# A change to a kernel

A Trainium2 kernel in raw Bass. Each change is traced through the code before it is run; then its result is given, and at the end why.

## The inputs

From the reference program:

~~~python
D_MODEL = 1024
BATCH = 1
SEQ = 2048
DEPTH = 1
DEC_BATCH = 8
DEC_SEQ = 1
PAST_LEN = 4096
PAGE_SIZE = 128
HEAD_DIM = 64
Q_BLOCK = 128
EPS = 1e-6
NEG_INF = -1e30
SCALE = HEAD_DIM ** -0.5
F32 = jnp.float32
A_WINDOWS = (128, 512, 2048)
A_DILATIONS = (1, 4, 16)
A_HPG = 2
A_HEADS = A_HPG * len(A_WINDOWS)
A_WIDTH = A_HEADS * HEAD_DIM
B_HEADS = 4
B_WIDTH = B_HEADS * HEAD_DIM
FGATE_BIAS0 = 8.0
C_HEADS = 6
C_INNER = C_HEADS * HEAD_DIM
C_GROUPS = 2
C_STATE = 128
C_CONV = 4
C_CONV_DIM = C_INNER + 2 * C_GROUPS * C_STATE
C_CHUNK = 128
MIX_WIDTH = A_WIDTH + B_WIDTH + C_INNER
D_FF = 2816
FFN_CONV = 3
REL_BUCKETS = 32
REL_MAX_DIST = 2048
IN_SIZES = (A_WIDTH, A_WIDTH, A_WIDTH, B_WIDTH, B_WIDTH, B_WIDTH, B_HEADS, C_INNER, C_CONV_DIM, C_HEADS)
IN_COLS = sum(IN_SIZES)
IN_SPLITS = tuple(int(s) for s in np.cumsum(IN_SIZES)[:-1])
kernel_name = "hybrid_dilated_fox_ssd_decoder_step"
~~~

The reference program's inputs, by name, type and shape:

~~~text
x_prompt: float32 [1, 2048, 1024]
x_sample: float32 [8, 1, 1024]
cache_win0: float32 [1, 8, 128, 2, 2, 64]
cache_win1: float32 [1, 8, 512, 2, 2, 64]
cache_win2: float32 [1, 8, 2048, 2, 2, 64]
cache_fox_kv: float32 [1, 320, 128, 2, 4, 64]
cache_fox_logf: float32 [1, 320, 128, 4]
state_ssm: float32 [1, 8, 6, 64, 128]
state_ssm_conv: float32 [1, 8, 3, 896]
state_ffn_conv: float32 [1, 8, 2, 2816]
page_table: int32 [8, 32]
rel_bias: float32 [32, 6]
ln_mix_w: float32 [1, 1024]
w_in: float32 [1, 1024, 3210]
fox_fgate_b: float32 [1, 4]
ssm_conv_w: float32 [1, 4, 896]
ssm_conv_b: float32 [1, 896]
ssm_dt_bias: float32 [1, 6]
ssm_A_log: float32 [1, 6]
ssm_D: float32 [1, 6]
ssm_norm_w: float32 [1, 384]
w_out: float32 [1, 1024, 1024]
ln_ffn_w: float32 [1, 1024]
w_up: float32 [1, 1024, 5632]
ffn_conv_w: float32 [1, 3, 2816]
ffn_conv_b: float32 [1, 2816]
w_down: float32 [1, 2816, 1024]
final_norm_w: float32 [1024]
~~~

## The kernel

This version passes the check below. Parts that the changes do not touch are left out, as marked.

~~~python
from contextlib import ExitStack, contextmanager
import numpy as np
import concourse.bass as bass
from concourse import mybir
F32 = mybir.dt.float32
F32R = mybir.dt.float32r
BF16 = mybir.dt.bfloat16
I32 = mybir.dt.int32
ALU = mybir.AluOpType
ACT = mybir.ActivationFunctionType
AX = mybir.AxisListType
P = 128
D_MODEL = 1024
KT = D_MODEL // P
SEQ = 2048
DEC = 8
TILES = SEQ // P
# ... lines 18 to 22 left out
EPS = 1e-6
# ... lines 24 to 38 left out
FF_TILES = D_FF // P
# ... lines 40 to 49 left out
    def __init__(self, sem):
        self.sem, self.base, self.n = sem, 0, 0
# ... lines 52 to 54 left out
    def link(self, eng, ins):
        self.mark(ins)
        eng.wait_ge(self.sem, self.base + self.n)
    @contextmanager
    def loop(self, i, trips, per_trip):
        base = self.base + self.n
        self.base, self.n = i * per_trip + base, 0
        yield
        assert self.n == per_trip, (self.n, per_trip)
        self.base, self.n = base + trips * per_trip, 0
def over_tiles(eng, body, steps=None, per_pair=0):
# ... lines 66 to 79 left out
    return bass.AP(tensor=ap_tensor, offset=offset, ap=[[0, parts]] + dims)
class Beside:
    def __init__(self, steps):
        self.steps = steps
        self.next_slot = next(steps, None)
# ... lines 85 to 88 left out
    H = B_HEADS
    QB = 512
    AUG = 4
    blocks = [(h, q) for h in range(H) for q in range(4)]
    NBLK = len(blocks)
    size = [4 * (q + 1) for _, q in blocks]
    first = [sum(size[:b]) for b in range(NBLK + 1)]
# ... lines 96 to 126 left out
    RING = 11
# ... lines 128 to 132 left out
        def sb(name, shape, dt=F32):
            return ctx.enter_context(nc.sbuf_tensor(f"fp_{name}", shape, dt))
        def ps(name, shape):
            return ctx.enter_context(nc.psum_tensor(f"fp_{name}", shape, F32))
        def sem(name):
            return ctx.enter_context(nc.semaphore(f"fp_{name}"))
# ... lines 139 to 160 left out
        index = sb("index", [P, 2], I32)
# ... lines 162 to 212 left out
        stored = [sem("stored0"), sem("stored1")]
# ... lines 214 to 370 left out
            def sums(a):
                b, x = divmod(a, 2)
                v.wait_ge(p_ready, a + 1)
                if x == 0:
                    if b:
                        v.wait_ge(o_done, b)
                    v.tensor_scalar(p_row[:], extra[0:DEC, 0], consts[0:DEC, IDENT, b:b + 1], None, ALU.mult
                                    ).then_inc(own_ready, 1)
                    dve.link(v, v.reduce_sum(den_dec[:, b], p_dec[:, 0], AX.X))
                    dve.link(v, v.tensor_tensor(den_dec[0:1, b], den_dec[0:1, b], extra[0:1, 0], ALU.add))
                else:
                    v.reduce_sum(den_part[:], p_dec[:, 1], AX.X)
                    dve.link(v, v.tensor_tensor(den_dec[:, b], den_dec[:, b], extra[:, 1], ALU.mult))
                    dve.link(v, v.tensor_tensor(den_dec[:, b], den_dec[:, b], den_part[:], ALU.add))
# ... lines 385 to 748 left out
    H = C_HEADS
    HG = H // C_GROUPS
    with ExitStack() as ctx:
        def sb(name, shape, dt=F32):
            return ctx.enter_context(nc.sbuf_tensor(name, shape, dt))
        def sem(name):
            return ctx.enter_context(nc.semaphore(name))
# ... lines 756 to 807 left out
        y_ps = x_ps
# ... lines 809 to 817 left out
        setup, gates_a, gates_mm, gates_tmp, gates_exp, diag_ready = (sem(f"sp_{n}") for n in (
            "setup", "gates_a", "gates_mm", "gates_tmp", "gates_exp", "diag_ready"))
        landed = [sem("sp_landed0"), sem("sp_landed1")]
        stored = [sem("sp_stored0"), sem("sp_stored1")]
# ... lines 822 to 1257 left out
            def convolve(c, half):
                if c == 0:
                    pe.wait_ge(diag_ready, 1)
                pe.wait_ge(in_ready, 2 * c + half + 1)
                pe.wait_ge(halo_ready, c + 1)
                if half and c >= 1:
                    pe.wait_ge(cb_ready, c)
                for k in range(*((4, CT) if half else (XT, 4))):
                    at = conv_ps[:, k * P:(k + 1) * P]
                    pe.matmul(at, diag[:, k, C_CONV], consts[:, ONES], start=True, stop=False)
                    for j in range(C_CONV):
                        last = pe.matmul(at, diag[:, k, j], xT[:, c % 2, k, j:j + P], start=False,
                                         stop=(j == C_CONV - 1))
                last.then_inc(conv_done, 1)
# ... lines 1272 to 1362 left out
def newton(v, dve, rstd, mean, root, tmp):
    dve.link(v, v.reciprocal(rstd, root))
    dve.link(v, v.tensor_tensor(tmp, rstd, rstd, ALU.mult))
    dve.link(v, v.tensor_tensor(tmp, tmp, mean, ALU.mult))
    dve.link(v, v.tensor_scalar(tmp, tmp, -0.5, 1.5, ALU.mult, ALU.add))
    return v.tensor_tensor(rstd, rstd, tmp, ALU.mult)
def over_pipeline(eng, body, steps=None, per=0):
# ... lines 1370 to 1381 left out
def out_project(nc, ma, mb, mc, x_d, w_d, consts_d, norm_w_d, lnw_d, x2_d, h2_d):
    H2 = 2 * GROUPS
    with ExitStack() as ctx:
        def sb(name, shape, dt=F32):
            return ctx.enter_context(nc.sbuf_tensor(f"op_{name}", shape, dt))
        def ps(name, shape):
            return ctx.enter_context(nc.psum_tensor(f"op_{name}_ps", shape, F32))
        def sem(name):
            return ctx.enter_context(nc.semaphore(f"op_{name}"))
# ... lines 1391 to 1400 left out
        part = sb("part", [P, ALL_TILES, 2])
# ... lines 1402 to 1411 left out
        x2 = sb("x2", [P, 2, D_MODEL])
        xn = sb("xn", [P, D_MODEL])
        h2 = sb("h2", [P, 2, KT, P])
        sq = sb("sq", [P, 2])
        root = sb("root", [P, 2])
        rstd = sb("rstd", [P, 2])
        tmp = sb("tmp", [P, 2])
# ... lines 1419 to 1421 left out
        setup, shares_exp, factors, c_mean, c_rooted = (sem(n) for n in (
            "setup", "shares_exp", "factors", "c_mean", "c_rooted"))
# ... lines 1424 to 1433 left out
        squared = sem("squared")
        mean_ready = sem("mean_ready")
        rooted = sem("rooted")
# ... lines 1437 to 1467 left out
            def body(t, slot, use, first, last):
                if not last:
                    sp.wait_ge(m_turned, t + 1)
                    load(t + 1, 1 - slot)
                    sp.wait_ge(x2_ready, t + 1)
                    load_x(t + 1, 1 - slot)
# ... lines 1474 to 1529 left out
            def body(t, slot, use, first, last):
                if not last:
                    split(t + 1, 1 - slot)
                if not first:
                    norm(t - 1, 1 - slot)
                    store(t - 1, 1 - slot)
# ... lines 1536 to 1543 left out
        def _(v):
# ... lines 1545 to 1578 left out
            def residual(t, slot):
# ... lines 1580 to 1589 left out
                v.wait_ge(mean_ready, t + 1)
                v.wait_ge(rooted, t + 2)
# ... lines 1592 to 1601 left out
            def body(t, slot, use, first, last):
                if not last:
                    split(t + 1, 1 - slot)
                if not first:
                    use_now[0] = use - 1 if slot == 0 else use
                    residual(t - 1, 1 - slot)
                    weigh(t - 1, 1 - slot)
# ... lines 1609 to 1613 left out
        def _(pe):
            pe.sem_inc(turned, 1)
            pe.sem_inc(mm_done, 1)
# ... lines 1617 to 1630 left out
            def body(t, slot, use, first, last):
# ... lines 1632 to 1634 left out
                if not first:
                    pe.wait_ge(x2_ready, t)
                if first:
# ... lines 1638 to 1640 left out
                for b, k in order:
                    cs = slice(b * 512, (b + 1) * 512)
                    if first and b == 0:
                        pe.wait_ge(w_ready, k + 1)
                    pe.matmul(acc_ps[:, slot, b], m_hi[:, slot, k], w_hi[:, k, cs], start=(k == 0), stop=False)
                    pe.matmul(acc_ps[:, slot, b], m_hi[:, slot, k], w_lo[:, k, cs], start=False, stop=False)
                    mm = pe.matmul(acc_ps[:, slot, b], m_lo[:, slot, k], w_hi[:, k, cs], start=False,
                                   stop=(k == KT - 1))
                mm.then_inc(mm_done, 1)
                if not first:
# ... lines 1651 to 1676 stand in the diff
        up_raw = sb("up_raw", [P, 2, KT, 2 * P])
        up_hi = sb("up_hi", [P, 2, KT, 2 * P], F32R)
        up_lo = sb("up_lo", [P, 2, KT, 2 * P], F32R)
        dn_raw = sb("dn_raw", [P, 2, D_MODEL])
        dn_hi = sb("dn_hi", [P, 2, D_MODEL], F32R)
        dn_lo = sb("dn_lo", [P, 2, D_MODEL], F32R)
        small = sb("small", [P, 2, FFN_CONV + 1 + HALO * DEC])
        gate = sb("gate", [P, 2, HALO + NT])
        conv = sb("conv", [P, W])
# ... lines 1686 to 1701 stand in the diff
        dn_landed = [sem(f"dn_landed{k}") for k in range(2)]
        up_hi_ready, up_ready = sem("up_hi_ready"), sem("up_ready")
        dn_hi_ready, dn_ready = sem("dn_hi_ready"), sem("dn_ready")
        gated = sem("gated")
        gate_ready = sem("gate_ready")
# ... lines 1707 to 1856 stand in the diff
                        dve.link(v, v.tensor_scalar(conv[:, ws:w], before[0], taps[0], tap_b, ALU.mult, ALU.add))
                    for k in range(1, FFN_CONV):
# ... lines 1859 to 1954 stand in the diff
        def sb(name, shape, dt=F32):
            return ctx.enter_context(nc.sbuf_tensor(f"dd_{name}", shape, dt))
        def ps(name, shape):
            return ctx.enter_context(nc.psum_tensor(f"dd_{name}_ps", shape, F32))
        def sem(name):
            return ctx.enter_context(nc.semaphore(f"dd_{name}"))
        ones = sb("ones", [P, P])
# ... lines 1962 to 1979 left out
        den_mm, weighed, o_mm, done, stored = (sem(n) for n in ("den_mm", "weighed", "o_mm", "done", "stored"))
# ... lines 1981 to 1983 left out
        def _(sp):
# ... lines 1985 to 1992 left out
            sp.wait_ge(done, 1)
            for g in range(GROUPS):
                sp.dma_start(ma[0:DEC, g * P:(g + 1) * P].rearrange("(a b) c -> a b c", a=1), row[:, g]
                             ).then_inc(stored, 16)
                sp.dma_start(ma[0:DEC, A_WIDTH + 4 * g:A_WIDTH + 4 * g + 4].rearrange("(a b) c -> a b c", a=1),
                             stat[:, g]).then_inc(stored, 16)
            sp.wait_ge(stored, 32 * GROUPS)
# ... lines 2000 to 2069 left out
def ssd_decode(nc, pb, consts_d, conv_rows_d, conv_state_d, heads_d, gates, state_d, bounce_d,
               s_ssm_d, s_conv_d, mc):
    H = C_HEADS
    XT = C_INNER // P
    NCV = C_CONV - 1
    with ExitStack() as ctx:
        def sb(name, shape, dt=F32):
            return ctx.enter_context(nc.sbuf_tensor(f"sd_{name}", shape, dt))
        def ps(name, shape):
            return ctx.enter_context(nc.psum_tensor(f"sd_{name}_ps", shape, F32))
        def sem(name):
            return ctx.enter_context(nc.semaphore(f"sd_{name}"))
# ... lines 2082 to 2086 left out
        conv = sb("conv", [DEC, CONV_DIM])
        tmp = sb("tmp", [DEC, CONV_DIM])
# ... lines 2089 to 2099 left out
        y_ps = ps("y", [P, 512])
        landed, a_ready, exp_done, conv_ready, tanh_ready, bounced, bc_landed, spread_ready = (sem(n) for n in (
            "landed", "a_ready", "exp_done", "conv_ready", "tanh_ready", "bounced", "bc_landed", "spread_ready"))
        turned, state_ready, yT_ready, y_turned, y_ready, squared, stored, out_done = (sem(n) for n in (
            "turned", "state_ready", "yT_ready", "y_turned", "y_ready", "squared", "stored", "out_done"))
# ... lines 2105 to 2210 left out
def project(nc, w_a, w_b, xT_d, lnw_d, pa, pb, gate_bias_d, gates, logf_p_d, logf_s_d, logf_stored, mixes,
            windows_s, windows_p, fox_s, fox_p, new_rows, caches, windows_out, state_ffn_d, s_ffn_old_d, copied):
    columns = [(w_a, pa, at, n) for at, n in A_BLOCKS] + [(w_b, pb, at, n) for at, n in B_BLOCKS]
    NB = len(columns)
# ... lines 2215 to 2219 left out
    steps = [(half, b, i) for half in range(2) for b in range(NB) for i in range(HALF + 1 - half)]
# ... lines 2221 to 2231 left out
        half, b, i = steps[n]
# ... lines 2233 to 2237 left out
    with ExitStack() as ctx:
        def sb(name, shape, dt=F32):
            return ctx.enter_context(nc.sbuf_tensor(f"pj_{name}", shape, dt))
        def sem(name):
            return ctx.enter_context(nc.semaphore(f"pj_{name}"))
        h_hi = sb("h_hi", [P, KT, HT], F32R)
        h_lo = sb("h_lo", [P, KT, HT], F32R)
# ... lines 2245 to 2250 left out
        sq = sb("sq", [P, KT, P])
# ... lines 2252 to 2254 left out
        root = sb("root", [P, ALL_TILES])
        rstd = sb("rstd", [P, ALL_TILES])
        tmp = sb("tmp", [P, 1])
# ... lines 2258 to 2271 left out
        hs_ready, h_hi_ready, h_ready = sem("hs_ready"), sem("h_hi_ready"), sem("h_ready")
        squared, added, summed, mean_ready, rooted, rstd_ready = (sem(n) for n in (
            "squared", "added", "summed", "mean_ready", "rooted", "rstd_ready"))
# ... lines 2275 to 2514 left out
        def _(pe):
# ... lines 2516 to 2521 left out
            for n in range(N):
# ... lines 2523 to 2525 left out
                if b == 0:
                    pe.wait_ge(h_ready, t + 1)
# ... lines 2528 to 2543 left out
def finish(nc, edge, p_ffn_d, copied, copied_count, new_rows, new_rows_count):
    with ExitStack() as ctx:
        stored = ctx.enter_context(nc.semaphore("fi_stored"))
        block = ctx.enter_context(nc.Block())
        @block.sync
        def _(sp):
            sp.dma_start(p_ffn_d, edge[:]).then_inc(stored, 16)
            sp.wait_ge(stored, 16)
# ... lines 2552 to 2559 left out
def program(nc, i, o):
    def scratch(name, shape):
        return nc.dram_tensor(name, shape, F32, kind="Internal").ap()
    T = ALL_TILES * P
    pa, pb = scratch("proj_a", [T, COLS_A]), scratch("proj_b", [T, COLS_B])
    ma, mb, mc = scratch("mix_a", [T, MIX_A]), scratch("mix_b", [T, B_WIDTH]), scratch("mix_c", [T, MIX_C])
    x2, h2 = scratch("x2", [T, D_MODEL]), scratch("h2", [ALL_TILES, P, KT, P])
# ... lines 2567 to 2569 left out
    with ExitStack() as ctx:
        copied = ctx.enter_context(nc.semaphore("copied"))
        new_rows = ctx.enter_context(nc.semaphore("new_rows"))
        logf_landed = ctx.enter_context(nc.semaphore("logf_landed"))
        logf_stored = ctx.enter_context(nc.semaphore("logf_stored"))
        kept = (copied, new_rows, logf_landed, logf_stored)
        gates = ctx.enter_context(nc.sbuf_tensor("gates", [P, ALL_TILES, B_HEADS + C_HEADS], F32))
        edge = ctx.enter_context(nc.sbuf_tensor("edge", [P, FF_TILES, FFN_CONV - 1], F32))
        project(nc, i["w_a"], i["w_b"], i["xT"], i["ln_mix"], pa, pb, i["gate_bias"], gates, o["p_logf"], o["s_logf"],
                logf_stored, (ma, mb, mc), wins_s, wins_p, o["s_fox"], o["p_fox"], new_rows,
                caches, wins_s, i["state_ffn"], o["s_ffn_old"], copied)
        fox_stage(nc, pa, i["consts"], gates, mb, i["table"], i["index"], i["fox_kv"], i["fox_logf"], o["s_logf"],
                  logf_landed, logf_stored)
        clear_semaphores(nc, kept)
        local_stage(nc, pa, pb, i["consts"], i["rel"], i["dist_prompt"], toep, i["conv_cols"], i["heads"],
                    gates, ma, mc, o["p_ssm"], o["p_conv"])
        dilated_decode(nc, pa, i["consts"], i["rel"], i["dist_sample"], caches, ma)
        ssd_decode(nc, pb, i["consts"], i["conv_rows"], i["state_conv"], i["heads"], gates, i["state"], bounce,
# ... lines 2588 to 2596 stand in the diff
    far = 16 + (np.log(np.maximum(dist, 1).astype(np.float32) / 16) / np.log(128.0).astype(np.float32) * 16
                ).astype(np.int32)
    return np.where(dist < 16, dist, np.minimum(far, BUCKETS - 1))
def constant_arrays():
    r = np.arange(P)
    k, n = r[:, None], r[None]
    squares = np.stack([k == n, k <= n, k > n, np.where(n > k, NEG, 0), np.ones((P, P)),
                        (k // PAGES == n // PAGES) & (k > n)]).astype(np.float32)
    prompt = np.zeros((BUCKETS + 1, GROUPS, 3 * P), np.float32)
    sample = np.zeros((BUCKETS, GROUPS + 1, P), np.float32)
    for g, d in enumerate(DILATIONS):
        for x in range(3 * P):
            steps = 2 * P - 1 - x
            if 0 <= steps <= P:
                prompt[bucket(steps * d), g, x] = 1
# ... lines 2612 to 2615 left out
    sample[0, GROUPS] = 1
# ... lines 2617 to 2625 left out
    squares, prompt, sample = constant_arrays()
    split = lambda w, n: w.reshape(n, P).T
    conv_rows = np.concatenate([a["ssm_conv_w"][0], a["ssm_conv_b"]], 0)
    small = np.concatenate([a["ffn_conv_w"][0].reshape(FFN_CONV, FF_TILES, P).transpose(1, 2, 0),
                            a["ffn_conv_b"][0].reshape(FF_TILES, P, 1),
                            a["state_ffn_conv"][0].reshape(DEC, FFN_CONV - 1, FF_TILES, P).transpose(2, 3, 1, 0)
                            .reshape(FF_TILES, P, -1)], 2)
# ... lines 2633 to 2684 left out
~~~

## The check

Each version is built for the chip and then run in the instruction-level simulator with its race detector on. The run must end, and the outputs must be finite and agree with the reference within bounds. A version can fail by a data race, a semaphore race, a deadlock, NaN or inf, wrong values, a read of memory that it has not written, or a refusal by the build. The simulator fills memory that was never written with NaN and refuses most reads of bytes that still belong to an earlier tile.

## Change 1, to the kernel above

~~~diff
--- before.py
+++ after.py
@@ -1651,26 +1651,41 @@
                     turn_out(t - 1)
             over_pipeline(pe, body)
             turn_out(16)
-def channel_mixer(nc, tag, sample, first_tile, h2_d, x2_d, w_up_d, w_down_d, small_d, final_w_d,
-                  edge, y_p_d, y_s_d, s_gate_d):
-    TT = TILES // 2
-    NT = TT * P + (DEC if sample else 0)
-    widths = [344] * 3 if sample else [512] * 2
-    nb = len(widths)
-    at = [sum(widths[:b]) for b in range(nb + 1)]
-    assert at[nb] == NT
-    YT = TT + (1 if sample else 0)
-    NA = YT * P
-    W = widths[0]
+class Half:
+    def __init__(self, sample, first_tile, prior):
+        self.tt = TILES // 2
+        self.sample = sample
+        self.nt = self.tt * P + (DEC if sample else 0)
+        self.widths = [344] * 3 if sample else [512] * 2
+        self.nb = len(self.widths)
+        self.at = [sum(self.widths[:b]) for b in range(self.nb + 1)]
+        assert self.at[self.nb] == self.nt
+        self.tiles = [(first_tile + i, i * P, P) for i in range(self.tt)] + ([(0, self.tt * P, DEC)] if sample else [])
+        self.yt = len(self.tiles)
+        blocks = prior.nb * FF_TILES if prior else 0
+        ahead = prior.nb - self.nb if prior else 0
+        self.blocks0 = blocks
+        self.one0, self.two0 = blocks + ahead, blocks + 2 * ahead
+        self.ff0 = FF_TILES if prior else 0
+        self.trip0 = FF_TILES // 2 if prior else 0
+        self.down0 = prior.yt * (FF_TILES // 2) if prior else 0
+        self.tile0 = prior.yt if prior else 0
+def channel_mixer(nc, h2_d, x2_d, w_up_d, w_down_d, small_d, final_w_d, edge, y_p_d, y_s_d, s_gate_d):
     HALO = FFN_CONV - 1
     TRIPS = FF_TILES // 2
+    RING = 3
+    first = Half(True, 1, None)
+    second = Half(False, 1 + TILES // 2, first)
+    halves = (first, second)
+    NT, YT, NB, W = first.nt, first.yt, first.nb, max(second.widths)
+    NA = YT * P
     with ExitStack() as ctx:
         def sb(name, shape, dt=F32):
-            return ctx.enter_context(nc.sbuf_tensor(f"{tag}_{name}", shape, dt))
+            return ctx.enter_context(nc.sbuf_tensor(f"cm_{name}", shape, dt))
         def ps(name, shape):
-            return ctx.enter_context(nc.psum_tensor(f"{tag}_{name}_ps", shape, F32))
+            return ctx.enter_context(nc.psum_tensor(f"cm_{name}_ps", shape, F32))
         def sem(name):
-            return ctx.enter_context(nc.semaphore(f"{tag}_{name}"))
+            return ctx.enter_context(nc.semaphore(f"cm_{name}"))
         h_hi = sb("h_hi", [P, KT, NT], F32R)
         h_lo = sb("h_lo", [P, KT, NT], F32R)
         y = sb("y", [P, YT, D_MODEL])
@@ -1686,16 +1701,19 @@
         a_hi = sb("a_hi", [P, 2, NA], F32R)
         a_lo = sb("a_lo", [P, 2, NA], F32R)
         s_gate = sb("s_gate", [P, FF_TILES, DEC])
-        sq = sb("sq", [P, YT])
+        final_w = sb("final_w", [P, D_MODEL])
+        sq = sb("sq", [P, 2, YT])
         root = sb("root", [P, YT])
         tmp = sb("tmp", [P, YT])
         rstd = sb("rstd", [P, YT])
-        g_ps = ps("g", [P, nb, 512])
-        u_ps = ps("u", [P, nb, 512])
+        g_ps = ps("g", [P, NB, 512])
+        u_ps = ps("u", [P, NB, 512])
         y_ps = ps("y", [P, 2, 512])
         setup = sem("setup")
-        y_landed = sem("y_landed")
         h_landed = [sem(f"h_landed{k}") for k in range(2)]
+        y_landed = [sem(f"y_landed{k}") for k in range(RING)]
+        stored = [sem(f"stored{k}") for k in range(RING)]
+        final_landed, gates_stored = sem("final_landed"), sem("gates_stored")
         h_hi_ready, h_ready = sem("h_hi_ready"), sem("h_ready")
         up_landed = [sem(f"up_landed{k}") for k in range(2)]
         small_landed = [sem(f"small_landed{k}") for k in range(2)]
@@ -1707,150 +1725,218 @@
         upped = sem("upped")
         conv_ready = sem("conv_ready")
         act_ready = sem("act_ready")
-        a_hi_ready, a_ready = sem("a_hi_ready"), sem("a_ready")
         prod_ready = sem("prod_ready")
         downed = sem("downed")
         added = sem("added")
-        squared, mean_ready, rooted, y_done, stored = (sem(n) for n in (
-            "squared", "mean_ready", "rooted", "y_done", "stored"))
+        squared, mean_ready, rooted, y_done = (sem(n) for n in ("squared", "mean_ready", "rooted", "y_done"))
         dve = Steps(sem("dve"))
         block = ctx.enter_context(nc.Block())
-        def sums(n):
-            return y_ps[:] if n % 2 == 0 else g_ps[:, 0:2]
         stage = y[:].rearrange("p t (k n) -> p t k n", k=KT)
-        tiles = [(first_tile + i, i * P, P) for i in range(TT)] + ([(0, TT * P, DEC)] if sample else [])
-        def over_trips(eng, body, steps=None, per=0):
-            with eng.Fori(0, TRIPS) as i:
-                if steps:
-                    with steps.loop(i, TRIPS, per):
-                        body(i)
-                else:
-                    body(i)
+        ring = dn_raw[:].rearrange("p s (k n) -> p s k n", k=KT)
+        def h_raw(m):
+            return stage[:, m] if m < YT else ring[:, (m - YT) % 2]
+        def h_count(m):
+            return m % 2, 16 * (m // 2 + 1)
+        def sums(H, n):
+            return y_ps[:] if (H.yt - 1 - n) % 2 == 0 else g_ps[:, 0:2]
+        norms = ([(0, YT)], [(0, 4), (4, 6), (6, 8)])
         @block.sync
         def _(sp):
-            def weights_up(i, s):
+            def load_h(m):
+                H = first if m < YT else second
+                k, count = h_count(m)
+                if m >= 2:
+                    sp.wait_ge(h_landed[k], count - 16)
+                if m in (YT, YT + 1):
+                    sp.wait_ge(dn_ready, FF_TILES + m - YT + 1)
+                elif m > YT:
+                    sp.wait_ge(h_ready, m - 1)
+                sp.dma_start(h_raw(m), h2_d[H.tiles[m - H.tile0][0]]).then_inc(h_landed[k], 16)
+            def load_x2(m):
+                H = first if m < YT else second
+                t = H.tiles[m - H.tile0][0]
+                if m < YT:
+                    sp.wait_ge(h_ready, m + 1)
+                if m >= RING:
+                    sp.wait_ge(y_landed[m % RING], 16 * (m // RING))
+                sp.dma_start(y[:, m - H.tile0], x2_d[t * P:(t + 1) * P, :]).then_inc(y_landed[m % RING], 16)
+            def store_y(m):
+                H = first if m < YT else second
+                t = H.tiles[m - H.tile0][0]
+                sp.wait_ge(y_done, m + 1)
+                if t == 0:
+                    sp.dma_start(y_s_d, y[0:DEC, m - H.tile0]).then_inc(stored[m % RING], 16)
+                else:
+                    sp.dma_start(y_p_d[(t - 1) * P:t * P, :], y[:, m - H.tile0]).then_inc(stored[m % RING], 16)
+            def load_up(H, i, s):
+                if not (H is first and isinstance(i, int) and i == 0):
+                    sp.wait_ge(up_ready, H.ff0 + i * 2 + s + 1)
                 sp.dma_start(up_raw[:, s], w_up_d[bass.ds(i * 2 + s, 1)].rearrange("a p k n -> (a p) k n")
                              ).then_inc(up_landed[s], 16)
-            def load_h(n):
-                sp.dma_start(stage[:, n], h2_d[tiles[n][0]]).then_inc(h_landed[n % 2], 16)
-            def load_x2(n):
-                t = tiles[n][0]
-                sp.dma_start(y[:, n], x2_d[t * P:(t + 1) * P, :]).then_inc(y_landed, 16)
-            for n in range(2):
-                load_h(n)
-            sp.dma_start(up_raw[:, 0], w_up_d[0]).then_inc(up_landed[0], 16)
-            sp.dma_start(up_raw[:, 1], w_up_d[1]).then_inc(up_landed[1], 16)
-            for n in range(2, len(tiles)):
-                sp.wait_ge(h_landed[n % 2], 16 * (n // 2))
-                load_h(n)
-            for n in range(len(tiles)):
-                sp.wait_ge(h_ready, n + 1)
-                load_x2(n)
-            def body(i):
-                for s in range(2):
-                    sp.wait_ge(conv_ready, (i * 2 + s + 1) * nb)
-                    sp.dma_start(small[:, s], small_d[bass.ds(i * 2 + s, 1)].rearrange("a p n -> (a p) n")
-                                 ).then_inc(small_landed[s], 16)
-                for s in range(2):
-                    sp.wait_ge(dn_ready, i * 2 + s + 1)
-                    sp.dma_start(dn_raw[:, s], w_down_d[bass.ds((i * 2 + s) * P, P), :]).then_inc(dn_landed[s], 16)
-            def ahead(i):
-                for s in range(2):
-                    sp.wait_ge(up_ready, i * 2 + s + 3)
-                    weights_up(i + 1, s)
+            def load_small(H, i, s):
+                if not (H is first and isinstance(i, int) and i == 0):
+                    sp.wait_ge(conv_ready, H.two0 + (i * 2 + s + 1) * H.nb)
+                sp.dma_start(small[:, s], small_d[bass.ds(i * 2 + s, 1)].rearrange("a p n -> (a p) n")
+                             ).then_inc(small_landed[s], 16)
+            def load_down(H, i, s):
+                if isinstance(i, int) and i == 0 and H is second:
+                    sp.wait_ge(h_ready, YT + second.yt - 1 + s)
+                elif not (isinstance(i, int) and i == 0):
+                    sp.wait_ge(dn_ready, H.ff0 + i * 2 + s + 1)
+                sp.dma_start(dn_raw[:, s], w_down_d[bass.ds((i * 2 + s) * P, P), :]).then_inc(dn_landed[s], 16)
+            def trip_ahead(H, i):
+                load_up(H, i + 1, 0), load_up(H, i + 1, 1)
+                load_small(H, i + 1, 0), load_small(H, i + 1, 1)
+                load_down(H, i + 1, 0), load_down(H, i + 1, 1)
+            load_h(0)
+            load_up(first, 0, 0)
+            load_h(1), load_h(2)
+            load_up(first, 0, 1)
+            load_small(first, 0, 0), load_small(first, 0, 1)
+            for m in range(3, YT):
+                load_h(m)
+            load_down(first, 0, 0), load_down(first, 0, 1)
+            for m in range(YT):
+                load_x2(m)
+            sp.dma_start(final_w[:], final_w_d.rearrange("(a n) -> a n", a=1).broadcast_to([P, D_MODEL])
+                         ).then_inc(final_landed, 16)
             with sp.Fori(0, TRIPS - 1) as i:
-                body(i)
-                ahead(i)
-            body(TRIPS - 1)
-            sp.wait_ge(dn_ready, FF_TILES + 1)
-            sp.dma_start(dn_raw[:, 0], final_w_d.rearrange("(a n) -> a n", a=1).broadcast_to([P, D_MODEL])
-                         ).then_inc(y_landed, 16)
+                trip_ahead(first, i)
+            load_up(second, 0, 0), load_up(second, 0, 1)
+            load_h(YT), load_h(YT + 1)
+            load_small(second, 0, 0), load_small(second, 0, 1)
+            for m in range(YT + 2, YT + second.yt):
+                load_h(m)
+            load_down(second, 0, 0), load_down(second, 0, 1)
+            load_up(second, 1, 0), load_up(second, 1, 1)
+            for m in range(RING):
+                store_y(m)
+            for m in range(YT):
+                sp.wait_ge(stored[m % RING], 16 * (m // RING + 1))
+                if m < second.yt:
+                    load_x2(YT + m)
+                if m + RING < YT:
+                    store_y(m + RING)
+            load_small(second, 1, 0), load_small(second, 1, 1)
+            load_down(second, 1, 0), load_down(second, 1, 1)
+            with sp.Fori(0, TRIPS - 2) as i:
+                trip_ahead(second, i + 1)
+            for m in range(YT, YT + second.yt):
+                store_y(m)
+            sp.dma_start(s_gate_d, s_gate[:]).then_inc(gates_stored, 16)
+            sp.wait_ge(gates_stored, 16)
+            for k in range(RING):
+                sp.wait_ge(stored[k], 16 * len(range(k, YT + second.yt, RING)))
         @block.gpsimd
         def _(pool):
-            pool.memset(a_hi[:, :, NT:].bitcast(F32), 0.0) if sample else None
-            pool.memset(a_lo[:, :, NT:].bitcast(F32), 0.0).then_inc(setup, 1) if sample else pool.sem_inc(setup, 1)
+            pool.memset(a_hi[:, :, NT:].bitcast(F32), 0.0)
+            pool.memset(a_lo[:, :, NT:].bitcast(F32), 0.0).then_inc(setup, 1)
             pool.sem_inc(up_ready, 2)
             pool.sem_inc(dn_ready, 2)
-            def body(i):
+            def trip(H, i):
                 for s in range(2):
-                    pool.wait_ge(up_hi_ready, i * 2 + s + 1)
-                    pool.wait_ge(upped, (i * 2 + s + 1) * nb)
+                    pool.wait_ge(up_hi_ready, H.ff0 + i * 2 + s + 1)
+                    pool.wait_ge(upped, H.two0 + (i * 2 + s + 1) * H.nb)
                     pool.tensor_tensor(up_lo[:, s], up_raw[:, s], up_hi[:, s].bitcast(F32), ALU.subtract
                                        ).then_inc(up_ready, 1)
                 for s in range(2):
-                    pool.wait_ge(dn_hi_ready, i * 2 + s + 1)
-                    pool.wait_ge(downed, i * YT + 1)
+                    pool.wait_ge(dn_hi_ready, H.ff0 + i * 2 + s + 1)
+                    pool.wait_ge(downed, H.down0 + i * H.yt + 1)
                     pool.tensor_tensor(dn_lo[:, s], dn_raw[:, s], dn_hi[:, s].bitcast(F32), ALU.subtract
                                        ).then_inc(dn_ready, 1)
-            over_trips(pool, body)
+            for H in halves:
+                with pool.Fori(0, TRIPS) as i:
+                    trip(H, i)
         @block.scalar
         def _(act):
-            for n, (t, c, w) in enumerate(tiles):
-                act.wait_ge(h_landed[n % 2], 16 * (n // 2 + 1))
-                act.activation(h_hi[:, :, c:c + w], stage[:, n, :, 0:w], ACT.Copy).then_inc(h_hi_ready, 1)
-            act.sem_inc(gate_ready, nb)
-            act.sem_inc(act_ready, 1)
-            def body(i):
+            def split_h(m):
+                H = first if m < YT else second
+                _, c, w = H.tiles[m - H.tile0]
+                k, count = h_count(m)
+                act.wait_ge(h_landed[k], count)
+                if H is second:
+                    act.wait_ge(upped, second.two0 + 2 * second.nb)
+                act.activation(h_hi[:, :, c:c + w], h_raw(m)[:, :, 0:w], ACT.Copy).then_inc(h_hi_ready, 1)
+            def split_up(H, i):
                 for s in range(2):
-                    act.wait_ge(up_landed[s], i * 16 + 16)
-                    act.wait_ge(upped, (i * 2 + s + 1) * nb)
+                    act.wait_ge(up_landed[s], (H.trip0 + i) * 16 + 16)
+                    act.wait_ge(upped, H.two0 + (i * 2 + s + 1) * H.nb)
                     act.activation(up_hi[:, s], up_raw[:, s], ACT.Copy).then_inc(up_hi_ready, 1)
+            def gates(H, i):
+                nb, at = H.nb, H.at
                 for s in range(2):
                     n0 = (i * 2 + s) * nb
                     for b in range(nb):
-                        act.wait_ge(gated, n0 + b + 1)
-                        act.wait_ge(prod_ready, n0 + nb)
-                        act.activation(gate[:, s, HALO + at[b]:HALO + at[b + 1]], g_ps[:, b, 0:widths[b]], ACT.Copy
+                        act.wait_ge(gated, H.blocks0 + n0 + b + 1)
+                        act.wait_ge(prod_ready, H.two0 + n0 + nb)
+                        act.activation(gate[:, s, HALO + at[b]:HALO + at[b + 1]], g_ps[:, b, 0:H.widths[b]], ACT.Copy
                                        ).then_inc(gate_ready, 1)
                     for b in range(nb):
-                        act.wait_ge(conv_ready, n0 + 2 * nb + b + 1)
-                        act.activation(gate[:, s, at[b]:at[b + 1]], conv[:, 0:widths[b]], ACT.Silu
+                        act.wait_ge(conv_ready, H.two0 + n0 + 2 * nb + b + 1)
+                        act.activation(gate[:, s, at[b]:at[b + 1]], conv[:, 0:H.widths[b]], ACT.Silu
                                        ).then_inc(act_ready, 1)
+            def split_down(H, i):
                 for s in range(2):
-                    act.wait_ge(dn_landed[s], i * 16 + 16)
-                    act.wait_ge(downed, i * YT + 1)
+                    act.wait_ge(dn_landed[s], (H.trip0 + i) * 16 + 16)
+                    act.wait_ge(downed, H.down0 + i * H.yt + 1)
                     act.activation(dn_hi[:, s], dn_raw[:, s], ACT.Copy).then_inc(dn_hi_ready, 1)
-            over_trips(act, body)
-            for n in range(YT):
-                act.wait_ge(added, (TRIPS - 1) * YT + n + 3)
-                act.activation(gate[:, 0, 0:D_MODEL], y[:, n], ACT.Square, accum_out=sq[:, n:n + 1]).then_inc(squared, 1)
-                act.wait_ge(squared, n + 1)
-            act.wait_ge(mean_ready, 1)
-            act.activation(root[:], sq[:], ACT.Sqrt).then_inc(rooted, 1)
-            for n, (t, c, w) in enumerate(tiles):
-                act.wait_ge(y_done, n + 1)
-                dst = y_s_d if t == 0 else y_p_d[(t - 1) * P:t * P, :]
-                act.dma_start(dst, y[0:w, n]).then_inc(stored, 16)
-            if sample:
-                act.dma_start(s_gate_d, s_gate[:]).then_inc(stored, 16)
-            act.wait_ge(stored, 16 * (YT + (1 if sample else 0)))
+            def squares(H):
+                for a, b in norms[halves.index(H)]:
+                    for n in range(a, b):
+                        act.wait_ge(added, H.down0 + (TRIPS - 1) * H.yt + n + 3)
+                        act.wait_ge(squared, H.tile0 + n)
+                        act.activation(gate[:, 0, HALO:HALO + D_MODEL], y[:, n], ACT.Square,
+                                       accum_out=sq[:, halves.index(H), n:n + 1]).then_inc(squared, 1)
+                    if H is second:
+                        act.wait_ge(mean_ready, 2 + norms[1].index((a, b)))
+                    else:
+                        act.wait_ge(mean_ready, 1)
+                    act.activation(root[:, a:b], sq[:, halves.index(H), a:b], ACT.Sqrt).then_inc(rooted, 1)
+            act.sem_inc(gate_ready, NB)
+            act.sem_inc(act_ready, 1)
+            split_h(0)
+            split_up(first, 0)
+            for m in range(1, YT):
+                split_h(m)
+            with act.Fori(0, TRIPS - 1) as i:
+                gates(first, i)
+                split_down(first, i)
+                split_up(first, i + 1)
+            gates(first, TRIPS - 1)
+            split_down(first, TRIPS - 1)
+            split_up(second, 0)
+            for m in range(YT, YT + second.yt):
+                split_h(m)
+            squares(first)
+            with act.Fori(0, TRIPS - 1) as i:
+                gates(second, i)
+                split_down(second, i)
+                split_up(second, i + 1)
+            gates(second, TRIPS - 1)
+            split_down(second, TRIPS - 1)
+            squares(second)
         @block.vector
         def _(v):
-            for n, (t, c, w) in enumerate(tiles):
-                v.wait_ge(h_hi_ready, n + 1)
-                v.tensor_tensor(h_lo[:, :, c:c + w], stage[:, n, :, 0:w], h_hi[:, :, c:c + w].bitcast(F32),
+            def finish_h(m):
+                H = first if m < YT else second
+                _, c, w = H.tiles[m - H.tile0]
+                v.wait_ge(h_hi_ready, m + 1)
+                v.tensor_tensor(h_lo[:, :, c:c + w], h_raw(m)[:, :, 0:w], h_hi[:, :, c:c + w].bitcast(F32),
                                 ALU.subtract).then_inc(h_ready, 1)
-            if sample:
-                v.memset(edge[:], 0.0).then_inc(setup, 1)
-            else:
-                v.sem_inc(setup, 1)
-            v.wait_ge(setup, 2)
-            v.sem_inc(prod_ready, 2 * nb)
-            v.sem_inc(conv_ready, 2 * nb)
-            v.sem_inc(added, 2)
-            def convolve(i, s):
+            def convolve(H, i, s):
+                nb, at = H.nb, H.at
                 n0 = (i * 2 + s) * nb
                 taps = [small[:, s, k:k + 1] for k in range(FFN_CONV)]
                 tap_b = small[:, s, FFN_CONV:FFN_CONV + 1]
                 before = [small[:, s, FFN_CONV + 1 + k * DEC:FFN_CONV + 1 + (k + 1) * DEC] for k in range(HALO)]
-                v.wait_ge(small_landed[s], i * 16 + 16)
-                v.wait_ge(prod_ready, n0 + nb)
+                v.wait_ge(small_landed[s], (H.trip0 + i) * 16 + 16)
+                v.wait_ge(prod_ready, H.two0 + n0 + nb)
                 dve.link(v, v.tensor_copy(gate[:, s, 0:HALO], edge[:, bass.ds(i * 2 + s, 1)].rearrange("p a n -> p (a n)")))
                 for b in range(nb):
-                    w = widths[b]
-                    ws = w - DEC if sample and b == nb - 1 else w
-                    v.wait_ge(gate_ready, n0 + nb + b + 1)
-                    v.wait_ge(act_ready, n0 + b + 1)
+                    w = H.widths[b]
+                    ws = w - DEC if H.sample and b == nb - 1 else w
+                    v.wait_ge(gate_ready, H.one0 + n0 + nb + b + 1)
+                    v.wait_ge(act_ready, H.blocks0 + n0 + b + 1)
                     dve.link(v, v.tensor_scalar(conv[:, 0:ws], gate[:, s, at[b]:at[b] + ws], taps[0], tap_b,
                                                 ALU.mult, ALU.add))
                     if ws != w:
@@ -1859,96 +1945,146 @@
                         last = v.scalar_tensor_tensor(out=conv[:, 0:ws], in0=gate[:, s, at[b] + k:at[b] + k + ws],
                                                       scalar=taps[k], in1=conv[:, 0:ws], op0=ALU.mult, op1=ALU.add)
                         if ws != w:
-                            src = before[k] if k < HALO else gate[:, s, HALO + NT - DEC:HALO + NT]
+                            src = before[k] if k < HALO else gate[:, s, HALO + H.nt - DEC:HALO + H.nt]
                             last = v.scalar_tensor_tensor(out=conv[:, ws:w], in0=src, scalar=taps[k],
                                                           in1=conv[:, ws:w], op0=ALU.mult, op1=ALU.add)
                         if k == 1 and b == nb - 1:
-                            end = at[nb] - (DEC if sample else 0)
+                            end = at[nb] - (DEC if H.sample else 0)
                             v.tensor_copy(edge[:, bass.ds(i * 2 + s, 1)].rearrange("p a n -> p (a n)"),
                                           gate[:, s, end:end + HALO])
-                            if sample:
+                            if H.sample:
                                 v.tensor_copy(s_gate[:, bass.ds(i * 2 + s, 1)].rearrange("p a n -> p (a n)"),
-                                              gate[:, s, HALO + NT - DEC:HALO + NT])
+                                              gate[:, s, HALO + H.nt - DEC:HALO + H.nt])
                         if k < FFN_CONV - 1:
                             dve.link(v, last)
                     last.then_inc(conv_ready, 1)
-            def multiply(i, s):
+            def multiply(H, i, s):
+                nb, at = H.nb, H.at
                 n0 = (i * 2 + s) * nb
                 for b in range(nb):
-                    w = widths[b]
-                    v.wait_ge(act_ready, n0 + b + 2)
-                    v.wait_ge(upped, n0 + 2 * nb + b + 1)
+                    w = H.widths[b]
+                    v.wait_ge(act_ready, H.blocks0 + n0 + b + 2)
+                    v.wait_ge(upped, H.two0 + n0 + 2 * nb + b + 1)
                     if b == 0:
-                        v.wait_ge(downed, i * YT + 1)
+                        v.wait_ge(downed, H.down0 + i * H.yt + 1)
                     cs = slice(at[b], at[b + 1])
                     g = gate[:, s, at[b]:at[b + 1]]
                     dve.link(v, v.tensor_tensor(g, g, u_ps[:, b, 0:w], ALU.mult))
                     dve.link(v, v.tensor_copy(a_hi[:, s, cs], g))
                     v.tensor_tensor(a_lo[:, s, cs], g, a_hi[:, s, cs].bitcast(F32), ALU.subtract
                                     ).then_inc(prod_ready, 1)
-            def body(i):
-                convolve(i, 0)
-                convolve(i, 1)
-                multiply(i, 0)
-                multiply(i, 1)
-                v.wait_ge(y_landed, 16 * YT)
-                for n in range(YT):
-                    v.wait_ge(downed, i * YT + n + 2)
-                    v.tensor_tensor(y[:, n], y[:, n], sums(n).rearrange("p a n -> p (a n)"), ALU.add
-                                    ).then_inc(added, 1)
-            over_trips(v, body, dve, 2 * (1 + nb * 4 + (1 if sample else 0)))
-            v.wait_ge(squared, YT)
-            dve.link(v, v.tensor_scalar(sq[:], sq[:], 1.0 / D_MODEL, EPS, ALU.mult, ALU.add))
-            v.sem_inc(mean_ready, 1)
-            v.wait_ge(rooted, 1)
-            dve.link(v, newton(v, dve, rstd[:], sq[:], root[:], tmp[:]))
-            v.wait_ge(y_landed, 16 * YT + 16)
+            def middle(H, i):
+                convolve(H, i, 0)
+                convolve(H, i, 1)
+                multiply(H, i, 0)
+                multiply(H, i, 1)
+            def add(H, i, n):
+                if isinstance(i, int) and i == 0:
+                    m = H.tile0 + n
+                    v.wait_ge(y_landed[m % RING], 16 * (m // RING + 1))
+                v.wait_ge(downed, H.down0 + i * H.yt + n + 2)
+                v.tensor_tensor(y[:, n], y[:, n], sums(H, n).rearrange("p a n -> p (a n)"), ALU.add).then_inc(added, 1)
+            def scale_of(H, part):
+                a, b = norms[halves.index(H)][part]
+                k = halves.index(H)
+                v.wait_ge(squared, H.tile0 + b)
+                dve.link(v, v.tensor_scalar(sq[:, k, a:b], sq[:, k, a:b], 1.0 / D_MODEL, EPS, ALU.mult, ALU.add))
+                v.sem_inc(mean_ready, 1)
+                v.wait_ge(rooted, k + part + 1)
+                dve.link(v, newton(v, dve, rstd[:, a:b], sq[:, k, a:b], root[:, a:b], tmp[:, a:b]))
+            def normed(n):
+                v.scalar_tensor_tensor(out=y[:, n], in0=y[:, n], scalar=rstd[:, n:n + 1], in1=final_w[:],
+                                       op0=ALU.mult, op1=ALU.mult).then_inc(y_done, 1)
+            def trip(H, i):
+                middle(H, i)
+                for n in range(H.yt):
+                    add(H, i, n)
+            for m in range(YT):
+                finish_h(m)
+            v.memset(edge[:], 0.0).then_inc(setup, 1)
+            v.wait_ge(setup, 2)
+            v.sem_inc(prod_ready, 2 * NB)
+            v.sem_inc(conv_ready, 2 * NB)
+            v.sem_inc(added, 2)
+            per = [2 * (1 + H.nb * 4 + (1 if H.sample else 0)) for H in halves]
+            trip(first, 0)
+            with v.Fori(0, TRIPS - 2) as i:
+                with dve.loop(i, TRIPS - 2, per[0]):
+                    trip(first, i + 1)
+            middle(first, TRIPS - 1)
             for n in range(YT):
-                v.scalar_tensor_tensor(out=y[:, n], in0=y[:, n], scalar=rstd[:, n:n + 1], in1=dn_raw[:, 0],
-                                       op0=ALU.mult, op1=ALU.mult).then_inc(y_done, 1)
+                add(first, TRIPS - 1, n)
+                if n > 0:
+                    finish_h(YT + n - 1)
+            v.wait_ge(final_landed, 16)
+            scale_of(first, 0)
+            for n in range(YT):
+                normed(n)
+            trip(second, 0)
+            with v.Fori(0, TRIPS - 2) as i:
+                with dve.loop(i, TRIPS - 2, per[1]):
+                    trip(second, i + 1)
+            middle(second, TRIPS - 1)
+            for n in range(5):
+                add(second, TRIPS - 1, n)
+            scale_of(second, 0)
+            normed(0)
+            add(second, TRIPS - 1, 5)
+            normed(1)
+            add(second, TRIPS - 1, 6)
+            normed(2), normed(3)
+            add(second, TRIPS - 1, 7)
+            scale_of(second, 1)
+            normed(4), normed(5)
+            scale_of(second, 2)
+            normed(6), normed(7)
         @block.tensor
         def _(pe):
-            pe.sem_inc(upped, 2 * nb)
+            pe.sem_inc(upped, 2 * NB)
             pe.sem_inc(downed, 1)
-            def project_up(i, s, half, ps_t, done):
+            def project_up(H, i, s, part, ps_t, done):
+                nb, at = H.nb, H.at
                 n0 = (i * 2 + s) * nb
                 for b in range(nb):
-                    if half == 0:
-                        pe.wait_ge(gate_ready, n0 + b + 1)
-                        pe.wait_ge(h_ready, sum(c < at[b + 1] for _, c, _ in tiles))
+                    if part == 0:
+                        pe.wait_ge(gate_ready, H.one0 + n0 + b + 1)
+                        pe.wait_ge(h_ready, H.tile0 + sum(c < at[b + 1] for _, c, _ in H.tiles))
                     else:
-                        pe.wait_ge(prod_ready, n0 + nb + b + 1)
+                        pe.wait_ge(prod_ready, H.two0 + n0 + nb + b + 1)
                     cs = slice(at[b], at[b + 1])
-                    out = ps_t[:, b, 0:widths[b]]
+                    out = ps_t[:, b, 0:H.widths[b]]
                     for k in range(KT):
-                        hi, lo = (w[:, s, k, half * P:(half + 1) * P] for w in (up_hi, up_lo))
+                        hi, lo = (w[:, s, k, part * P:(part + 1) * P] for w in (up_hi, up_lo))
                         pe.matmul(out, hi, h_hi[:, k, cs], start=(k == 0), stop=False)
                         pe.matmul(out, hi, h_lo[:, k, cs], start=False, stop=False)
                         last = pe.matmul(out, lo, h_hi[:, k, cs], start=False, stop=(k == KT - 1))
                     last.then_inc(done, 1)
-            def body(i):
-                pe.wait_ge(added, i * YT + 2)
+            def trip(H, i):
+                nb, at = H.nb, H.at
+                pe.wait_ge(added, H.down0 + i * H.yt + 1)
                 for s in range(2):
-                    pe.wait_ge(up_ready, i * 2 + s + 3)
-                    project_up(i, s, 0, g_ps, gated)
+                    pe.wait_ge(up_ready, H.ff0 + i * 2 + s + 3)
+                    project_up(H, i, s, 0, g_ps, gated)
                 for s in range(2):
-                    project_up(i, s, 1, u_ps, upped)
-                pe.wait_ge(dn_ready, i * 2 + 4)
-                pe.wait_ge(gate_ready, (i + 1) * 2 * nb + nb)
-                for n in range(YT):
-                    need = next(b for b in range(nb) if at[b + 1] >= min((n + 1) * P, NT)) + 1
-                    pe.wait_ge(prod_ready, (i * 2 + 1) * nb + 2 * nb + need)
-                    pe.wait_ge(added, i * YT + n + 1)
+                    project_up(H, i, s, 1, u_ps, upped)
+                pe.wait_ge(dn_ready, H.ff0 + i * 2 + 4)
+                pe.wait_ge(gate_ready, H.one0 + (i + 1) * 2 * nb + nb)
+                for n in range(H.yt):
+                    need = next(b for b in range(nb) if at[b + 1] >= min((n + 1) * P, H.nt)) + 1
+                    pe.wait_ge(prod_ready, H.two0 + (i * 2 + 1) * nb + 2 * nb + need)
+                    pe.wait_ge(added, H.down0 + i * H.yt + max(n + 1, 2))
+                    out = sums(H, n)
                     for b in range(2):
                         cs = slice(b * 512, (b + 1) * 512)
                         ts = slice(n * P, (n + 1) * P)
                         for k in range(2):
-                            pe.matmul(sums(n)[:, b], a_hi[:, k, ts], dn_hi[:, k, cs], start=(k == 0), stop=False)
-                            pe.matmul(sums(n)[:, b], a_hi[:, k, ts], dn_lo[:, k, cs], start=False, stop=False)
-                            last = pe.matmul(sums(n)[:, b], a_lo[:, k, ts], dn_hi[:, k, cs], start=False,
-                                             stop=(k == 1))
+                            pe.matmul(out[:, b], a_hi[:, k, ts], dn_hi[:, k, cs], start=(k == 0), stop=False)
+                            pe.matmul(out[:, b], a_hi[:, k, ts], dn_lo[:, k, cs], start=False, stop=False)
+                            last = pe.matmul(out[:, b], a_lo[:, k, ts], dn_hi[:, k, cs], start=False, stop=(k == 1))
                     last.then_inc(downed, 1)
-            over_trips(pe, body)
+            for H in halves:
+                with pe.Fori(0, TRIPS) as i:
+                    trip(H, i)
 def dilated_decode(nc, pa, consts_d, rel_d, onehot_d, caches, ma):
     NB2 = DEC * 2
     with ExitStack() as ctx:
@@ -2588,9 +2724,7 @@
                    o["s_ssm"], o["s_conv"], mc)
         clear_semaphores(nc, kept)
         out_project(nc, ma, mb, mc, i["x"], i["w_out"], i["consts"], i["norm_w"], i["ln_ffn"], x2, h2)
-        for half in range(2):
-            channel_mixer(nc, f"cm{half}", half == 0, 1 + half * (TILES // 2), h2, x2, i["w_up"], i["w_down"],
-                          i["ffn_small"], i["final_w"], edge, o["y_p"], o["y_s"], o["s_gate"])
+        channel_mixer(nc, h2, x2, i["w_up"], i["w_down"], i["ffn_small"], i["final_w"], edge, o["y_p"], o["y_s"], o["s_gate"])
         finish(nc, edge, o["p_edge"], copied, 16 * (2 + DEC // 4 + DEC), new_rows, 16 * (4 * GROUPS + 2))
 def bucket(dist):
     dist = np.asarray(dist)
~~~

### Trace

1. Hunks in order.
- Hunk 1: class `Half` holds per-half constants. `channel_mixer` serves both halves. W becomes 512 (`conv`).
- Hunk 2: adds `final_w` and `sq [P,2,YT]`. `y_landed` and `stored` become rings of 3. `final_landed` and `gates_stored` are new.
- Hunk 3: SP order is rewritten. `dn_raw` is lent as `ring` for the second half's h tiles. All semaphore counts are offset. `sums` parity changes, squares go to `gate[:,0,HALO:]`, and stores move to SP.
- Hunk 4: `convolve` to PE. `add`, `scale_of` and `normed` are split out, and PE waits `added` one lower at a trip's start.
- Hunk 5: one call replaces two.

2. Constants. First: nb=3, yt=9, nt=1032, offsets 0. Second: nb=2, yt=8, nt=1024, blocks0=66, one0=67, two0=68, ff0=22, trip0=11, down0=99, tile0=9. FF_TILES=22, TRIPS=11.

3. Does SBUF still fit? Bytes per partition:
- h_hi+h_lo 66048, y 36864, up_* 49152, dn_* 24576.
- small 160, gate 8272, conv 2048, a_* 18432, s_gate 704, final_w 4096.
- sq 72, root/tmp/rstd 108. Sum 210532.
- `gates` 680 and `edge` 176 give 211388.

The Trainium skill's SBUF page gives about 208 KiB, so about 1,400 remain. Padding the small tensors to 32 bytes adds under 200. PSUM is 3+3+2 = 8 banks, as before. It fits.

4. `up_raw` and `up_hi`. `up_ready` starts at 2. `load_up` waits ff0+2i+s+1; the slot's former user is global f-2, whose subtract gives 2+(f-1)=f+1, equal. Second trip 0 waits 23 and 24. `split_up` waits `upped` two0+(2i+s+1)nb. The first half ends at 6+66=72. For second i=0, s=0 the wait is 70, past f=20's 69; s=1 waits 72. For i=1, s=0 it is 74 = 72+2, local f=0 done. These hold.

5. `small`: `conv_ready` ends the first half at 72. Second (0,0) waits 70 against f=20's 69, and (0,1) waits 72. (1,0) waits 74, one local convolve. The Silu wait two0+n0+2nb+b+1 is 73 for the first second-half block. `act_ready` starts at 1 and reaches 67; convolve waits 66+0+1=67 and multiply waits 68. All match.

6. `gate` and `g_ps`: `gate_ready` starts at 3 and ends the first half at 69. Convolve waits 67+2+1=70 for block 0, correct. PE writes g bank 0 of the second half after 68 (the last read of bank 0 gives 67), and bank 1 after 69 (its read gives 68). ACT's copy waits `gated` 67, the first new block, and `prod_ready` 70 for slot 0 (f=20 gives 69). u banks: PE waits 71 and 72 where 70 and 71 free them. These close.

7. Can PE enter a trip while DVE still reads g_ps? `pe.wait_ge(added, H.down0 + i * H.yt + 1)` leaves one add pending. `(H.yt - 1 - n) % 2 == 0` makes the last tile of every trip use `y_ps`. So the pending add touches y_ps banks only, and the last g_ps user (n=yt-2) has finished. In the down phase, n=0 of the first half (y_ps) waits 9i+2, all former adds. In the second half n=1 is the first y_ps user and waits 99+8i+2. n=2 waits 3 past the base, which is add 0. g_ps as sums also needs the gate reads: `gate_ready` waits 67+4(i+1)+2 = 69+4(i+1), exactly all of them. No bank is shared in time, which is what the skill's PSUM page asks for.

8. `dn_raw` as h ring. m=9 and m=10 wait `dn_ready` 23 and 24, the last subtracts of slots 0 and 1. m=11..16 wait `h_ready` m-1, so tile m-2 is consumed by DVE, and by ACT through `h_hi_ready`. The last in slot 0 is m=15 and in slot 1 m=16. `load_down(second,0,s)` waits 9+8-1+s = 16 and 17. Correct. `h_landed`: m=9 waits 64 on odd parity, where 1, 3, 5, 7 have landed.

9. Is h_hi overwritten while PE reads it? `act.wait_ge(upped, second.two0 + 2 * second.nb)` is 72, every first-half up projection. DVE's h_lo write follows `h_hi_ready`. PE's second half waits `h_ready` 13 for block 0 and 17 for block 1. Closed.

10. y slots. Second tile m' = 9+m goes to y[:,m] after `stored[m%3]` reaches 16(m//3+1). For m=4 that is stored[1] ≥ 32, the sum of stores 1 and 4, and store 4 was issued only after store 1's wait. `y_landed[0]` before m=9 waits 48, three loads. Add in second trip 0 waits 16(m//3+1), 64 for m=9. Each ring semaphore has one DMA in flight there, which meets the DMA page's warning about two DMAs sharing one semaphore. The final stores 9..16 do share, but only the totals are waited for: 16*6, 16*6, 16*5.

11. Deadlock at the seam? SP's load_h(11) needs finish_h(9), after add(first,10,1), which PE supplies without second-half data. ACT does split_down(10), split_up(second,0), split_h(9..16), then squares. SP has issued up(second,0) before h(9), so nothing circles. SP then waits `up_ready` 25 and 26, which Pool reaches since `upped` 72 is there. store_y(0) needs y_done 1, from squares(first), whose inputs are all loaded. SP loads x2 for the second half before waiting `conv_ready` 74, and DVE convolves before its adds. `load_down(second,1,0)` waits 25, reached after ACT's split_down(second,0). No cycle.

12. Norms. First: `mean_ready` 1, `rooted` 1. Second parts: ACT waits 2, 3, 4 and DVE waits `rooted` 2, 3, 4. Part 0 needs squared 13 and adds 0..3, with five already done. Part 1 needs squared 15 and add 5, issued after normed(0). Part 2 needs 17 with add 7 done. `added` for n is 99+80+n+3 = 2+179+n+1. ACT squares write gate[:,0,2:1026], which avoids the halo that convolve(second,0,0) may write early at 0:2. ACT's later gate copies follow `mean_ready`, which follows all 9 squares. root's reuse follows `mean_ready` 2, after DVE's first newton. Each `normed` follows linked DVE steps issued after its add.

13. `dve.loop` count: convolve gives 1+2nb (+1 with sample) and multiply 2nb, so 2(1+4nb+1)=28 and 2(1+8)=18, equal to `per`. Trips outside the loops (0 and 10) advance n normally. Loop indices cover 1..9. SP's `trip_ahead(second, i+1)` loads trips 2..10 after 0 and 1 by hand. Edge values for the second half were written by DVE in the first, with links in between.

14. Other operands: Pool touches SBUF only, and DVE's add has one PSUM input. `final_w` lands before `final_landed` 16 is waited on. s_gate's store follows y_done 17. Tile 8 of the first half stores only y[0:DEC]. Index forms such as `H.ff0 + i * 2` rely on int-plus-expression support, which no printed line contradicts.

15. No fault was found. The riskiest access is the h tiles in `dn_raw`, closed by `sp.wait_ge(h_ready, YT + second.yt - 1 + s)` and `sp.wait_ge(dn_ready, FF_TILES + m - YT + 1)`. Next are the relaxed `added` wait, closed by the parity in `sums`, and the SBUF margin of about 1.4 KB. The forecast is a pass.

Verdict before the run: it passes the check (chance of passing: 86 in 100).

### Result

The version passed the check. It also gave the right result on a Trainium2 chip.

## Why change 1 passed

A near version deadlocked:

~~~text
DeadlockException: Deadlock detected!
simulate(): machine quiescent with 18 timeline(s) still parked — deadlock:
  core 0 I-20337: parked on SemWait { wait: SyncWait { sync_type: semaphore, id: 132, ant_name: Some("cm_conv_ready"), wait_mode: sem_ge_imm, wait_value: Some(3), wait_reg: None }, receive_overhead_ns: 0 }
  core 0 I-20714: parked on SemWait { wait: SyncWait { sync_type: semaphore, id: 154, ant_name: Some("cm_h_landed1"), wait_mode: sem_ge_imm, wait_value: Some(32), wait_reg: None }, receive_overhead_ns: 8 }
[cut]
~~~

From that version to this one:

~~~diff
--- before.py
+++ after.py
@@ -1775,5 +1775,6 @@
                              ).then_inc(up_landed[s], 16)
             def load_small(H, i, s):
-                sp.wait_ge(conv_ready, H.two0 + (i * 2 + s + 1) * H.nb)
+                if not (H is first and isinstance(i, int) and i == 0):
+                    sp.wait_ge(conv_ready, H.two0 + (i * 2 + s + 1) * H.nb)
                 sp.dma_start(small[:, s], small_d[bass.ds(i * 2 + s, 1)].rearrange("a p n -> (a p) n")
                              ).then_inc(small_landed[s], 16)
~~~

The place most exposed to a hang was the startup order on SP. SP calls `load_small(first, 0, 0)` after h tiles 0, 1 and 2, and only then runs `for m in range(3, YT): load_h(m)`.

The first increment of `conv_ready` is `v.sem_inc(conv_ready, 2 * NB)`, worth 6. DVE issues it only after `finish_h(m)` for all nine tiles. Each of these needs ACT's `split_h(m)`, which needs the h load.

The near version waited unconditionally for `H.two0 + (i * 2 + s + 1) * H.nb`, which is 0 + 1*3 = 3 at the start. Its message shows exactly that: `cm_conv_ready` parked at 3, and `cm_h_landed1` parked at 32. The value 32 is tile 3's count, 16*(3//2+1). So SP waited on DVE, DVE on ACT, and ACT on a load that SP had not issued.

This version skips the wait with `if not (H is first and isinstance(i, int) and i == 0):`. `small` has no earlier reader at that point, so nothing needs protecting. Later loads keep the wait.

The deciding rule comes from the code: an engine's waits block its later instructions, and the credit is issued behind work that those instructions feed. The message confirms it.

The trace in hindsight. One clause was wrong, without effect on the forecast: step 12 says that `convolve(second,0,0)` may write the halo early, but DVE first waits for `squared` 9 in `scale_of(first, 0)`, so that write follows all nine squares. The pass rested on steps 3 to 12, whose counts recompute correctly, such as `conv_ready` 72 at the end of the first half, `added` 9i+1 at a trip's start, and 211388 bytes.

There is a gap. Step 11 looks for a cycle only "at the seam", and step 5 starts `small` at the second half. Neither follows SP from `load_h(2)` through `load_small(first, 0, 0)` to `load_h(3)`, where the near version hung.

Step 3's padding to 32 bytes and step 14's index forms rest on builder behaviour that is not printed. The passing build settles both the fit and those forms for this version.

To carry over. When loads are reordered on one queue and their slot waits depend on credits that another engine grants after its own startup work, trace the first fill as well as the steady state and the seam. Check that no wait on such a credit precedes a load which that startup work needs.
